# Startup load order, and a finer hand-over between Vector and Scalar engines in the prompt cross-attention softmax

A Trainium2 kernel in raw Bass, reviewed for correctness before it was run.

## The reference

~~~python
import jax, jax.numpy as jnp
from jax import lax
import numpy as np
D_MODEL = 1024
BATCH = 1
SEQ = 1024
DEPTH = 1
DEC_BATCH = 8
DEC_SEQ = 4
PAST_LEN = 8192
PAGE_SIZE = 128
D_CONV = D_MODEL // 2
D_POOL = D_MODEL - D_CONV
D_MIX = D_CONV + D_POOL
CONV_WIDTH = 31
CONV_CTX = CONV_WIDTH - 1
CONV_HEADS = 8
POOL_WINDOWS = (2, 4, 8, 16)
N_POOL_GROUPS = len(POOL_WINDOWS)
POOL_GROUP = D_POOL // N_POOL_GROUPS
POOL_CTX = max(POOL_WINDOWS) - 1
N_MEM = 256
X_HEADS = 4
X_HEAD_DIM = D_MODEL // X_HEADS
D_FF = 4 * D_MODEL
LN_EPS = 1e-5
DN_ALPHA = (2.0 * DEPTH) ** 0.25
DN_BETA = (8.0 * DEPTH) ** -0.25
kernel_name = "hybrid_conv_pool_xattn_decoder_step"
def layer_norm(x, g, b):
    xf = x.astype(jnp.float32)
    mu = jnp.mean(xf, axis=-1, keepdims=True)
    var = jnp.mean(jnp.square(xf - mu), axis=-1, keepdims=True)
    y = (xf - mu) * lax.rsqrt(var + LN_EPS)
    return (y * g.astype(jnp.float32) + b.astype(jnp.float32)).astype(x.dtype)
def group_norm_tokens(x, g, b):
    B, T, C = x.shape
    xf = x.astype(jnp.float32).reshape(B, T, CONV_HEADS, C // CONV_HEADS)
    mu = jnp.mean(xf, axis=-1, keepdims=True)
    var = jnp.mean(jnp.square(xf - mu), axis=-1, keepdims=True)
    y = ((xf - mu) * lax.rsqrt(var + LN_EPS)).reshape(B, T, C)
    return (y * g.astype(jnp.float32) + b.astype(jnp.float32)).astype(x.dtype)
def conv_branch(u, ctx, conv_w, conv_b, gn_g, gn_b):
    u_ext = jnp.concatenate([ctx.astype(u.dtype), u], axis=1)
    y = lax.conv_general_dilated(
        u_ext, conv_w[:, None, :].astype(u.dtype), window_strides=(1,), padding="VALID",
        dimension_numbers=("NWC", "WIO", "NWC"), feature_group_count=D_CONV)
    y = group_norm_tokens(y + conv_b, gn_g, gn_b)
    return jax.nn.silu(y), u_ext[:, -CONV_CTX:]
def pool_branch(p, ctx, pos0, pool_w, pool_scale):
    B, T, _ = p.shape
    p_ext = jnp.concatenate([ctx.astype(p.dtype), p], axis=1)
    L = p_ext.shape[1]
    pf = p_ext.astype(jnp.float32).reshape(B, L, N_POOL_GROUPS, POOL_GROUP)
    csum = jnp.cumsum(pf, axis=1)
    pos = pos0 + jnp.arange(T)
    means = []
    for gi, w in enumerate(POOL_WINDOWS):
        c = csum[:, :, gi]
        c_shift = jnp.pad(c, ((0, 0), (w, 0), (0, 0)))[:, :L]
        win_sum = (c - c_shift)[:, POOL_CTX:]
        count = jnp.minimum(pos + 1, w).astype(jnp.float32)[None, :, None]
        means.append(win_sum / count)
    mean = jnp.stack(means, axis=2)
    delta = (mean - pf[:, POOL_CTX:]).astype(p.dtype)
    mixed = jnp.einsum("btgc,gcd->btgd", delta, pool_w).reshape(B, T, D_POOL)
    return mixed * pool_scale, p_ext[:, -POOL_CTX:]
def mem_kv(mem, xk_w, xv_w):
    B, M, _ = mem.shape
    k = (mem @ xk_w).reshape(B, M, X_HEADS, X_HEAD_DIM)
    v = (mem @ xv_w).reshape(B, M, X_HEADS, X_HEAD_DIM)
    return k, v
def cross_attn(x, k, v, xq_w, xo_w):
    B, T, _ = x.shape
    q = (x @ xq_w).reshape(B, T, X_HEADS, X_HEAD_DIM)
    s = jnp.einsum("bthd,bmhd->bhtm", q, k.astype(q.dtype)).astype(jnp.float32) * (X_HEAD_DIM ** -0.5)
    a = jax.nn.softmax(s, axis=-1).astype(x.dtype)
    o = jnp.einsum("bhtm,bmhd->bthd", a, v.astype(x.dtype)).reshape(B, T, D_MODEL)
    return o @ xo_w
def decoder_layer(x, conv_ctx, pool_ctx, mem_k, mem_v, pos0,
                  w_in, b_in, conv_w, conv_b, gn_g, gn_b, pool_w, pool_scale, w_out,
                  ln1_g, ln1_b, xq_w, xo_w, ln2_g, ln2_b, w1, b1, w2, b2, ln3_g, ln3_b):
    h = x @ w_in + b_in
    a, g, p = jnp.split(h, [D_CONV, 2 * D_CONV], axis=-1)
    u = a * jax.nn.sigmoid(g)
    o_conv, conv_new = conv_branch(u, conv_ctx, conv_w, conv_b, gn_g, gn_b)
    o_pool, pool_new = pool_branch(p, pool_ctx, pos0, pool_w, pool_scale)
    mix = jnp.concatenate([o_conv, o_pool], axis=-1) @ w_out
    x = layer_norm(DN_ALPHA * x + mix, ln1_g, ln1_b)
    x = layer_norm(DN_ALPHA * x + cross_attn(x, mem_k, mem_v, xq_w, xo_w), ln2_g, ln2_b)
    f = jnp.square(jax.nn.relu(x @ w1 + b1)) @ w2 + b2
    x = layer_norm(DN_ALPHA * x + f, ln3_g, ln3_b)
    return x, conv_new, pool_new
def setup_inputs(seed: int = 0) -> dict:
    key = jax.random.key(seed)
    ks = iter(jax.random.split(key, 40))
    nrm = lambda shape, scale: jax.random.normal(next(ks), shape, jnp.float32) * scale
    d_in = 2 * D_CONV + D_POOL
    return {
        "x_prompt": nrm((BATCH, SEQ, D_MODEL), 1.0),
        "x_sample": nrm((DEC_BATCH, DEC_SEQ, D_MODEL), 1.0),
        "mem_prompt": nrm((BATCH, N_MEM, D_MODEL), 1.0),
        "cache_mem_k": nrm((DEPTH, DEC_BATCH, N_MEM, X_HEADS, X_HEAD_DIM), 1.0),
        "cache_mem_v": nrm((DEPTH, DEC_BATCH, N_MEM, X_HEADS, X_HEAD_DIM), DN_BETA),
        "state_conv": nrm((DEPTH, DEC_BATCH, CONV_CTX, D_CONV), 0.5),
        "state_pool": nrm((DEPTH, DEC_BATCH, POOL_CTX, D_POOL), 1.0),
        "w_in": nrm((DEPTH, D_MODEL, d_in), D_MODEL ** -0.5),
        "b_in": nrm((DEPTH, d_in), 0.02),
        "conv_w": nrm((DEPTH, CONV_WIDTH, D_CONV), CONV_WIDTH ** -0.5),
        "conv_b": nrm((DEPTH, D_CONV), 0.02),
        "gn_g": 1.0 + nrm((DEPTH, D_CONV), 0.02),
        "gn_b": nrm((DEPTH, D_CONV), 0.02),
        "pool_w": nrm((DEPTH, N_POOL_GROUPS, POOL_GROUP, POOL_GROUP), POOL_GROUP ** -0.5),
        "pool_scale": 1.0 + nrm((DEPTH, D_POOL), 0.1),
        "w_out": nrm((DEPTH, D_MIX, D_MODEL), D_MIX ** -0.5 * DN_BETA),
        "ln1_g": 1.0 + nrm((DEPTH, D_MODEL), 0.02),
        "ln1_b": nrm((DEPTH, D_MODEL), 0.02),
        "xq_w": nrm((DEPTH, D_MODEL, D_MODEL), D_MODEL ** -0.5),
        "xk_w": nrm((DEPTH, D_MODEL, D_MODEL), D_MODEL ** -0.5),
        "xv_w": nrm((DEPTH, D_MODEL, D_MODEL), D_MODEL ** -0.5 * DN_BETA),
        "xo_w": nrm((DEPTH, D_MODEL, D_MODEL), D_MODEL ** -0.5 * DN_BETA),
        "ln2_g": 1.0 + nrm((DEPTH, D_MODEL), 0.02),
        "ln2_b": nrm((DEPTH, D_MODEL), 0.02),
        "w1": nrm((DEPTH, D_MODEL, D_FF), D_MODEL ** -0.5),
        "b1": nrm((DEPTH, D_FF), 0.02),
        "w2": nrm((DEPTH, D_FF, D_MODEL), D_FF ** -0.5 * DN_BETA),
        "b2": nrm((DEPTH, D_MODEL), 0.02),
        "ln3_g": 1.0 + nrm((DEPTH, D_MODEL), 0.02),
        "ln3_b": nrm((DEPTH, D_MODEL), 0.02),
    }
def reference(x_prompt, x_sample, mem_prompt, cache_mem_k, cache_mem_v, state_conv, state_pool,
              w_in, b_in, conv_w, conv_b, gn_g, gn_b, pool_w, pool_scale, w_out,
              ln1_g, ln1_b, xq_w, xk_w, xv_w, xo_w, ln2_g, ln2_b, w1, b1, w2, b2, ln3_g, ln3_b):
    n_prompt = x_prompt.shape[0]
    hp, hs = x_prompt, x_sample
    mk_p, mv_p, conv_p, conv_s, pool_p, pool_s = [], [], [], [], [], []
    for l in range(DEPTH):
        lw = (w_in[l], b_in[l], conv_w[l], conv_b[l], gn_g[l], gn_b[l], pool_w[l], pool_scale[l],
              w_out[l], ln1_g[l], ln1_b[l], xq_w[l], xo_w[l], ln2_g[l], ln2_b[l],
              w1[l], b1[l], w2[l], b2[l], ln3_g[l], ln3_b[l])
        k_p, v_p = mem_kv(mem_prompt, xk_w[l], xv_w[l])
        hp, c_p, q_p = decoder_layer(
            hp, jnp.zeros((n_prompt, CONV_CTX, D_CONV), hp.dtype),
            jnp.zeros((n_prompt, POOL_CTX, D_POOL), hp.dtype), k_p, v_p, 0, *lw)
        hs, c_s, q_s = decoder_layer(
            hs, state_conv[l], state_pool[l], cache_mem_k[l], cache_mem_v[l], PAST_LEN, *lw)
        mk_p.append(k_p)
        mv_p.append(v_p)
        conv_p.append(c_p)
        conv_s.append(c_s)
        pool_p.append(q_p)
        pool_s.append(q_s)
    return (hp, hs, jnp.stack(mk_p), jnp.stack(mv_p), jnp.stack(conv_p), jnp.stack(conv_s),
            jnp.stack(pool_p), jnp.stack(pool_s))
_drawn_inputs = setup_inputs
def setup_inputs(seed=0):
    import zlib
    import numpy as np
    out = dict(_drawn_inputs(seed))
    spreads = {}
    factors = {'b_in': 2.689,
     'conv_b': 6.293,
     'gn_g': 21.4,
     'gn_b': 22.128,
     'ln1_g': 2.729,
     'ln1_b': 2.741,
     'ln2_g': 2.706,
     'ln2_b': 2.747,
     'b1': 4.62,
     'b2': 18.826,
     'ln3_g': 7.581,
     'ln3_b': 8.015,
     'pool_scale': 3.84}
    for name, (base, spread) in spreads.items():
        noise = np.random.default_rng([zlib.crc32(name.encode()), seed]).standard_normal(out[name].shape)
        drawn = base * np.exp(spread * noise) if base else spread * noise
        out[name] = __import__('jax').numpy.asarray(drawn.astype(out[name].dtype))
    for name, factor in factors.items():
        out[name] = (out[name] * factor).astype(out[name].dtype)
    return out
~~~

## The kernel before

This version passed the check below.

Parts that the change does not touch are left out, as marked.

~~~python
from contextlib import ExitStack
import concourse.bass as bass
from concourse import mybir
P = 128
D = 1024
NB = D // P
TP = 1024
SB, ST = 8, 4
TS = SB * ST
T = TP + TS
D_CONV = 512
CB = D_CONV // P
PB = 4
TAPS = 31
CTX = TAPS - 1
WINDOWS = (2, 4, 8, 16)
PCTX = 15
NMEM = 256
HEADS = 4
FF = 4096
FFG = 4
GB = FF // P // FFG
ALPHA = 2.0 ** 0.25
SCALE = 256.0 ** -0.5
EPS = 1e-5
CHUNKS = ((0, 384), (384, 768), (768, 1056))
TILES = tuple(128 * t for t in range(8)) + (T - P,)
NT = len(TILES)
SLAB = NB * P
EXT = TP + CTX
DEXT = ST + CTX
PEXT = TP + PCTX
DPEXT = ST + PCTX
BLK = 2 * T
S_A, S_P, S_K, S_V, S_E1, S_E2, S_XQ, S_XO, S_FF = 0, 8, 12, 20, 28, 32, 36, 44, 52
MEM_SLABS = S_E1 - S_K
NSLAB = S_FF + FFG * 2 * GB
GROWS = 3 * 2 * CB
COLS = {}
# ... lines 40 to 45 left out
NPAR = _at
RING = 5
NCONST = 3 * P
SIX = {b: 1 for b in range(6)}
LN_MEAN = {6: 2, 7: 1}
def times(n, banks):
    return {b: n * k for b, k in banks.items()}
LINEAR = (times(4, SIX), (2, 5))
ONE_BANK = ({0: 4, 3: 4}, (0, 3))
HALVES = (times(4, SIX), (5,))
STAGES = [("A", *LINEAR), ("P", times(2, SIX), (2, 5)), ("K", *ONE_BANK), ("V", {0: 1, 1: 1, 3: 1, 4: 1}, (3, 4)),
# ... lines 57 to 64 left out
FREED, FILLED = {}, {}
# ... lines 66 to 71 left out
def decoder_step(nc, xT, memT, slabs, pool_w, params, consts, conv_state, pool_state, dec_kv,
                 yT, kT, v_out, conv_p, conv_s, pool_p, pool_s):
    f32, f32r = mybir.dt.float32, mybir.dt.float32r
    ALU = mybir.AluOpType
    ACT = mybir.ActivationFunctionType
    AX = mybir.AxisListType.X
    ctx = ExitStack()
    BASE = 16512
    O_XH = BASE
    O_XL = O_XH + NB * T * 4
    O_Q = O_XL + NB * T * 4
    O_W = O_Q + NB * BLK * 4
    O_KV = O_W + 6 * SLAB * 4
    O_S = O_KV + 32768
    O_PAR = O_S + 4 * T * 4
    O_CON = O_PAR + -(-NPAR // 8) * 32
    O_SMALL = O_CON + NCONST * 4
# ... lines 89 to 125 left out
    poolw = qf[:, CB - 1, BLK - PB * P:BLK]
    inv128, inv64, ident = con[:, 0:P], con[:, P:2 * P], con[:, 2 * P:3 * P]
    def col(name, i=0, n=1):
        c = COLS[name] + i
        return par[:, c:c + n] if isinstance(c, int) else par[:, bass.ds(c, n)]
    ps = [ctx.enter_context(nc.psum_tensor(f"bank{b}", [P, 512], f32)) for b in range(8)]
    sems = {}
    def sem(name):
        if name not in sems:
            sems[name] = ctx.enter_context(nc.semaphore(name))
# ... lines 136 to 139 left out
    class Own:
        def __init__(self, eng, name):
            self.eng, self.sem, self.n = eng, sem(name), 0
        def done(self, ins):
            ins.then_inc(self.sem, 1)
            self.n += 1
            return self.n
        def wait(self, n=None):
            self.eng.wait_ge(self.sem, self.n if n is None else n)
        def link(self, ins):
            self.done(ins)
            self.wait()
    def conv_dec(i):
        return qf[:, i, EXT:EXT + SB * DEXT].rearrange("p (b n) -> p b n", b=SB)
    def pool_dec(g):
        return qf[:, CB + g, PEXT:PEXT + SB * DPEXT].rearrange("p (b n) -> p b n", b=SB)
    def by_request(ap):
        return ap.rearrange("p (b n) -> p b n", b=SB)
    def over_blocks(ap, n=NB):
        return ap.unsqueeze(1).broadcast_to([P, n, ap.shape[-1]])
    def slab_arrived(eng, stage, n, p, c, i, last=2):
        b = 3 * p + c
        if c == last:
            eng.wait_ge(used, n + 1)
        else:
            eng.wait_ge(full[b], FILLED[stage][b] + i + 1)
        return b
    def halves(w, p):
        return w[:, p, :].rearrange("p (a n) -> p a n", a=2)
    ctx.enter_context(nc.allow_non_contiguous_dma(reason="the state's rows are short"))
    block = ctx.enter_context(nc.Block())
    @block.sync
    def _(sp):
        def load(n, p):
            sp.dma_start(raw[:, p, :], slabs[bass.ds(n, 1)].rearrange("a p n -> p (a n)")).then_inc(sem(f"raw_in{p}"), 16)
        def load_once(out, in_, name):
            sp.dma_start(out, in_).then_inc(sem(name), 16)
        load(0, 0)
        load(1, 1)
        load_once(par[:], params, "const_in")
        load_once(memf[:, 1], memT, "mem_in")
        load_once(con[:], consts, "const_in")
        for i in range(CB):
            load_once(conv_dec(i)[:, :, 0:CTX], conv_state[:, i], "conv_state_in")
        for g in range(PB):
            load_once(pool_dec(g)[:, :, 0:PCTX], pool_state[:, g], "pool_state_in")
        load_once(poolw, pool_w, "pool_w_in")
        def loads(lo, hi):
            with sp.Fori(lo // 2, hi // 2) as i:
                for p in range(2):
                    sp.wait_ge(split_done, 2 * i + p - 1)
                    load(2 * i + p, p)
        loads(2, S_K)
        for n in range(S_K, S_E1):
            k = (n - S_K) % 4
            if n < S_K + 2:
                sp.wait_ge(split_done, n - 1)
            elif n >= S_K + 4:
                sp.wait_ge(split_done, n - 3)
            sp.dma_start(raw_slots[k], slabs[n].rearrange("p (a n) -> p a n", a=2)).then_inc(sem(f"raw_in{k}"), 16)
        loads(S_E1, S_XO + 4)
        sp.wait_ge(sem("x_restored"), 2 * NB)
        for n in range(4 * SB):
            if n >= RING:
                sp.wait_ge(sem("dec_used"), n - RING + 1)
            sp.dma_start(dkv[:, n % RING, :], dec_kv[n]).then_inc(sem(f"dec_in{n % RING}"), 16)
        loads(S_XO + 4, NSLAB)
        for c, (a, z) in enumerate(CHUNKS):
            for h in range(2):
                sp.wait_ge(sem("x_norm"), NB * (6 + c) + 4 * (h + 1))
# ... lines 210 to 214 left out
        sp.wait_ge(sem("conv_out"), 32 * CB)
        for g in range(PB):
            sp.wait_ge(sem(f"pool_out{g}"), 32)
    @block.gpsimd
    def _(pool):
# ... lines 220 to 222 left out
        pool.wait_ge(sem("one_set"), 1)
        def split(n, p, turn, own=0):
            pool.wait_ge(sem(f"raw_in{p}"), 16 * (turn + 1 - own // 4))
            if not (isinstance(n, int) and n < 2):
                pool.wait_ge(used, n - 1)
                pool.sem_inc(sem("slot_turned"), 1)
            pool.tensor_tensor(wh[:, p, :], raw[:, p, :], one, ALU.mult).then_inc(high_done, 1)
            pool.wait_ge(high_done, n + 1 - own)
            pool.tensor_tensor(wl[:, p, :], raw[:, p, :], wh[:, p, :].bitcast(f32), ALU.subtract).then_inc(split_done, 1)
# ... lines 232 to 248 left out
        pool.memset(qf[:, 0:CB, 0:CTX], 0.0).then_inc(sem("pad_done"), 1)
        pool.memset(qf[:, CB:NB, 0:PCTX], 0.0).then_inc(sem("pad_done"), 1)
        for i in range(CB):
            split(2 + 2 * i, 0, 1 + i)
            for b in range(6):
                pool.wait_ge(free[b], FREED["A"][b] + i + 1)
            pool.tensor_tensor(qf[:, i, CTX:EXT], s[:, 3, 0:TP], s[:, 2, 0:TP], ALU.mult).then_inc(sem("u_done"), 1)
            pool.tensor_tensor(conv_dec(i)[:, :, CTX:DEXT], by_request(s[:, 3, TP:T]), by_request(s[:, 2, TP:T]),
                               ALU.mult).then_inc(sem("u_done"), 1)
            split(3 + 2 * i, 1, 1 + i)
        splits(10, 12)
# ... lines 260 to 326 left out
    def _(pe):
# ... lines 328 to 334 left out
        def slab_chunk(stage, p, c, i, parts, a, z, ready, signal):
# ... lines 336 to 343 left out
            last.then_inc(signal, 1)
        def slab(stage, n, p, i, parts, chunks=CHUNKS, ready=None, after=None):
            pe.wait_ge(split_done, n + 1)
            for c, (a, z) in enumerate(chunks):
# ... lines 348 to 364 left out
        def mem_parts(k, a, z):
            return mem[:, 0, k, a:z], mem[:, 1, k, a:z]
        def pairs(stage, n0, lo, hi, parts, chunks=CHUNKS, ready=None):
            with pe.Fori(lo, hi) as i:
                for p in range(2):
                    slab(stage, n0 + 2 * i + p, p, i, parts, chunks, ready)
        def first_pair(stage, n0, parts, chunks=CHUNKS, ready=None):
            for p in range(2):
                slab(stage, n0 + p, p, 0, parts, chunks, ready if p == 0 else None)
# ... lines 374 to 379 left out
        MEM = ((0, NMEM),)
# ... lines 381 to 400 left out
        for g in range(PB):
            pe.wait_ge(sem("delta_done"), 2 * (g + 1))
            for c, (a, z) in enumerate(CHUNKS):
# ... lines 404 to 410 left out
                last.then_inc(full[b], 1)
        def half_slab(stage, n, p, turn, k0, after=None, blocks=(0, 1)):
            pe.wait_ge(split_done, n + 1)
            for m in blocks:
# ... lines 415 to 423 left out
        def gn_means(i):
            pe.wait_ge(sem("conv_kept"), i + 1)
            for c, (a, z) in enumerate(CHUNKS):
                u = 3 * i + c
                b = 6 + u % 2
                take(b, FREED["GM"][b] + u // 2)
                pe.matmul(ps[b][:, 0:z - a], inv64, qf[:, i, a:z], start=True, stop=True).then_inc(full[b], 1)
        def gn_variances(i):
            pe.wait_ge(sem("gn_sq"), i + 1)
# ... lines 433 to 441 left out
        def gn_spread(i):
            for c, (a, z) in enumerate(CHUNKS):
# ... lines 444 to 446 left out
                row = 2 * (CB * c + i)
                pe.matmul(ps[b][:, 0:z - a], gsel[:, row:row + 2, :], s[0:GROWS, 0, 0:z - a], start=True, stop=True).then_inc(full[b], 1)
        for i in range(CB - 1):
            gn_means(i)
        pe.wait_ge(sem("mix_low"), PB)
        half_slab("E1", S_E1, 0, 0, CB)
        half_slab("E1", S_E1 + 1, 1, 1, CB)
# ... lines 454 to 463 left out
        def ln_pivot(n):
            pe.wait_ge(sem("ln_y"), n)
            for c, (a, z) in enumerate(CHUNKS):
                b = 6 + c % 2
                take(b, FREED[f"C{n}"][b] + c // 2)
                pe.matmul(ps[b][:, 0:z - a], inv128, xf[:, 0, a:z], start=True, stop=True).then_inc(full[b], 1)
        def ln_stats(n, c):
            a, z = CHUNKS[c]
# ... lines 472 to 475 left out
            pe.matmul(ps[c][:, 0:z - a], inv64, src[:, 0, a:z], start=True, stop=False)
            pe.matmul(ps[c][:, 0:z - a], inv64, xf[:, NB - 1, a:z], start=False, stop=True).then_inc(full[c], 1)
            pe.wait_ge(sem("ln_sq7"), 3 * (n - 1) + c + 1)
            take(3 + c, FREED[f"T{n}"][3 + c])
            pe.matmul(ps[3 + c][:, 0:z - a], inv64, src[:, 1, a:z], start=True, stop=False)
            pe.matmul(ps[3 + c][:, 0:z - a], inv64, src[:, 3, a:z], start=False, stop=True).then_inc(full[3 + c], 1)
        pe.wait_ge(sem("mix_low"), PB + CB)
        half_slab("E2", S_E2, 0, 0, 0)
        ln_pivot(1)
# ... lines 485 to 507 left out
        def prob_transposes(i, hh):
            for t in range(2):
                pe.wait_ge(sem("prob_done"), 2 * i + t + 1)
                b = 4 + t
                take(b, FREED["ATT"][b] + 2 * i + hh)
# ... lines 513 to 531 left out
        ROWS = HEADS * ST
# ... lines 533 to 581 left out
        prob_transposes(3, 0)
        pe.wait_ge(sem("dec_q"), HEADS)
        dec_scores(0)
        prob_transposes(3, 1)
# ... lines 586 to 625 left out
    def _(act):
        own = Own(act, "act_own")
        def load(out, in_, name):
            act.dma_start(out, in_).then_inc(sem(name), 16)
        for c, (a, z) in enumerate(CHUNKS):
            for h in range(2):
                load(xf[:, 4 * h:4 * h + 4, a:z], xT[:, 4 * h:4 * h + 4, a:z], f"x_in{c}{h}")
        for c, (a, z) in enumerate(CHUNKS):
            for h in range(2):
                act.wait_ge(sem(f"x_in{c}{h}"), 16)
                act.copy(xh[:, 4 * h:4 * h + 4, a:z], xf[:, 4 * h:4 * h + 4, a:z]).then_inc(sem("x_high"), 1)
        act.wait_ge(sem("mem_in"), 16)
        act.copy(mem[:, 0], memf[:, 1]).then_inc(sem("mem_high"), 1)
        act.wait_ge(sem("const_in"), 32)
        for i in range(CB):
            if i >= 1:
                act.wait_ge(sem("u_done"), 2 * i)
            for c, (a, z) in enumerate(CHUNKS):
                b = slab_arrived(act, "A", S_A + 2 * i, 0, c, i)
                act.activation(s[:, 3, a:z], ps[b][:, 0:z - a], ACT.Identity, bias=col("b_in", i)).then_inc(free[b], 1)
            for c, (a, z) in enumerate(CHUNKS):
                b = slab_arrived(act, "A", S_A + 2 * i + 1, 1, c, i)
                act.activation(s[:, 2, a:z], ps[b][:, 0:z - a], ACT.Sigmoid, bias=col("b_in", CB + i)).then_inc(free[b], 1)
            act.wait_ge(sem("u_done"), 2 * (i + 1))
            act.dma_start(conv_p[:, i], qf[:, i, EXT - CTX:EXT]).then_inc(sem("conv_out"), 16)
            act.wait_ge(sem("conv_state_in"), 16 * CB)
            act.dma_start(conv_s[:, i], conv_dec(i)[:, :, ST:DEXT]).then_inc(sem("conv_out"), 16)
        def keep_conv(i):
            act.wait_ge(sem("conv_done"), i + 1)
            if i == 0:
                act.wait_ge(sem("conv_out"), 16 * 2 * CB)
            act.copy(qf[:, i, 0:T], s[:, i % 2, :]).then_inc(sem("conv_kept"), 1)
        def pool_inputs(g):
            p, turn = g % 2, g // 2
            if True:
                for c, (a, z) in enumerate(CHUNKS):
                    b = slab_arrived(act, "P", S_P + g, p, c, turn)
                    zp = min(z, TP)
                    ins = act.activation(qf[:, CB + g, PCTX + a:PCTX + zp], ps[b][:, 0:zp - a], ACT.Identity,
                                         bias=col("b_in", 2 * CB + g))
                    if z > TP:
                        own.done(ins)
                        ins = act.activation(pool_dec(g)[:, :, PCTX:DPEXT], by_request(ps[b][:, zp - a:z - a]),
                                             ACT.Identity, bias=col("b_in", 2 * CB + g))
                    ins.then_inc(free[b], 1)
                    if z > TP:
                        own.wait()
                        act.wait_ge(free[b], FREED["P"][b] + turn + 1)
                act.wait_ge(free[3 * p], FREED["P"][3 * p] + turn + 1)
                act.wait_ge(free[3 * p + 1], FREED["P"][3 * p + 1] + turn + 1)
                act.wait_ge(sem("pool_state_in"), 16 * PB)
                act.dma_start(pool_p[:, g], qf[:, CB + g, PEXT - PCTX:PEXT]).then_inc(sem(f"pool_out{g}"), 16)
                act.dma_start(pool_s[:, g], pool_dec(g)[:, :, ST:DPEXT]).then_inc(sem(f"pool_out{g}"), 16)
        def slab_high(n):
            p, k, turn = n % 2, (n - S_K) % 4, (n - S_K) // 4
            before = S_K // 2 if k < 2 else 0
            act.wait_ge(sem(f"raw_in{k}"), 16 * (before + turn + 1))
            act.wait_ge(used, n - 1)
            act.copy(halves(wh, p), raw_slots[k]).then_inc(sem("mem_w_high"), 1)
        keep_conv(0)
        for g in range(PB - 1):
            pool_inputs(g)
        slab_high(S_K)
        pool_inputs(PB - 1)
        slab_high(S_K + 1)
        keep_conv(1)
        for j in range(NB):
            slab_high(S_K + 2 + j)
            b = slab_arrived(act, "K", S_K + j, j % 2, 0, j // 2, last=0)
            act.copy(kf[:, j, :], ps[b][:, 0:NMEM]).then_inc(sem("k_full"), 1)
            act.copy(kh[:, j, :], ps[b][:, 0:NMEM]).then_inc(free[b], 1)
        act.wait_ge(sem("k_full"), NB)
        act.dma_start(kT, kf[:]).then_inc(sem("k_out"), 16)
        for n in range(S_V + 2, S_E1):
            slab_high(n)
        act.wait_ge(used, S_E1)
        for b in (0, 1, 3, 4):
            mt, i = divmod(b, 3)
            if mt == 0:
                act.wait_ge(full[b], FILLED["V"][b] + 1)
# ... lines 706 to 710 left out
        keep_conv(2)
        for g in range(PB):
            banks = [3 * (g % 2) + c for c in range(3)]
            act.wait_ge(full[banks[2]], FILLED["PM"][banks[2]] + g // 2 + 1)
            for c, (a, z) in enumerate(CHUNKS):
                b = banks[c]
                act.wait_ge(full[b], FILLED["PM"][b] + g // 2 + 1)
                act.activation(qf[:, CB + g, T + a:T + z], ps[b][:, 0:z - a], ACT.Copy, scale=col("pool_scale", g))\
                    .then_inc(free[b], 1)
            for b in banks:
# ... lines 721 to 737 left out
        def ln(n, scr):
# ... lines 739 to 759 left out
            def std(c):
                a, z = CHUNKS[c]
                act.wait_ge(sem("ln_var"), 3 * (n - 1) + c + 1)
                act.activation(scr[:, 2, a:z], scr[:, 2, a:z], ACT.Sqrt, bias=col("eps")).then_inc(sem("ln_std"), 1)
            def affine(c, half):
                a, z = CHUNKS[c]
                for j in range(4 * half, 4 * half + 5):
                    if j < 4 * half + 4:
                        if n == 3 and j == 6:
                            act.wait_ge(sem("ln_pool_scaled"), c + 1)
                        elif j % 2 == 0:
                            act.wait_ge(sem("ln_scaled"), (4 if n < 3 else 3) * c + 12 * (n - 1) + j // 2 + 1)
                        act.activation(xf[:, j, a:z], xf[:, j, a:z], ACT.Identity, scale=col(f"ln{n}_g", j),
                                       bias=col(f"ln{n}_b", j)).then_inc(sem("x_norm"), 1)
                    if j > 4 * half and n < 3:
                        act.wait_ge(sem("x_norm"), NB * (3 * (n - 1) + c) + j)
                        act.copy(xh[:, j - 1, a:z], xf[:, j - 1, a:z]).then_inc(sem("x_norm_high"), 1)
            square(0)
            square(1)
            mean_square(0)
            std(0)
            square(2)
            for c in range(3):
                if c < 2:
                    mean_square(c + 1)
                affine(c, 0)
                if c < 2:
                    std(c + 1)
                affine(c, 1)
        ln(1, s)
        with act.Fori(0, 4) as i:
            for p in range(2):
                for c, (a, z) in enumerate(CHUNKS):
                    b = slab_arrived(act, "XQ", S_XQ + 2 * i + p, p, c, i)
                    act.copy(q[:, bass.ds(2 * i + p, 1), 0, a:z], ps[b][:, 0:z - a].unsqueeze(1)).then_inc(sem("q_high"), 1)
        def prob_exp(t):
            act.wait_ge(sem("neg_max"), t + 1)
            for h in range(HEADS):
                b = 2 * (t % 2) + h // 2
                if t >= 2 and h == 0:
                    f = 4 + t % 2
                    act.wait_ge(full[f], FILLED["ATT"][f] + 2 * (t // 2))
                ins = act.activation(prob[:, t % 2, h * NMEM:(h + 1) * NMEM], ps[b][:, (h % 2) * NMEM:(h % 2 + 1) * NMEM],
                                     ACT.Exp, bias=small[:, 8 * (t % 2) + h:8 * (t % 2) + h + 1], scale=SCALE,
                                     accum_out=small[:, 16 + 8 * (t % 2) + h:16 + 8 * (t % 2) + h + 1])
                ins.then_inc(sem("exp_done"), 1)
                if h % 2:
                    act.wait_ge(sem("exp_done"), 4 * t + h + 1)
                    act.sem_inc(free[b], 1)
        def prob_t_high(i, hh):
            for t in range(2):
                b = 4 + t
                act.wait_ge(full[b], FILLED["ATT"][b] + 2 * i + hh + 1)
                if i:
                    act.wait_ge(full[7], FILLED["ATT"][7] + 2 * i + hh - 1)
                act.copy(pth[:, hh, :, t * P:(t + 1) * P], ps[b][:].rearrange("p (j n) -> p j n", j=4))\
                    .then_inc(sem("prob_t_high"), 1)
        def o_high(i, hh):
            for j in range(2):
                b = 6 + j
                act.wait_ge(full[b], FILLED["ATT"][b] + 2 * i + hh + 1)
                f = 4 * hh + 2 * j
                act.copy(q[:, f:f + 2, 0, 2 * P * i:2 * P * (i + 1)], ps[b][:].rearrange("p (j n) -> p j n", j=2))\
                    .then_inc(sem("o_high"), 1)
        prob_exp(0)
        prob_exp(1)
# ... lines 826 to 834 left out
        R = HEADS * ST
        def dec_prob_t(n):
# ... lines 837 to 839 left out
            act.wait_ge(sem("dec_pt"), n + 1)
            act.sem_inc(free[b], 1)
        def dec_out(n):
            if n == 0:
# ... lines 844 to 852 left out
        for n in range(SB):
            act.wait_ge(sem("dec_max"), n + 1)
            act.activation(dprob[:, n, :], ps[n % 4][0:R, 0:NMEM], ACT.Exp, bias=small[0:R, 48 + n:49 + n], scale=SCALE,
                           accum_out=small[0:R, 56 + n:57 + n]).then_inc(free[n % 4], 1)
            if n >= 2:
                dec_prob_t(n - 2)
# ... lines 859 to 863 left out
        act.wait_ge(sem("dec_picked"), 2)
        act.copy(q[:, :, 0, TP:T], ps[2][:, 0:NMEM].rearrange("p (f n) -> p f n", n=TS)).then_inc(sem("o_high"), 1)
        ln(2, s)
        for g in range(FFG):
            stage, n0 = f"W1{g}", S_FF + g * 2 * GB
            for i in range(GB // 2):
                for p in range(2):
                    j = 2 * i + p
                    for c, (a, z) in enumerate(CHUNKS):
                        done = 24 * g + 3 * j + c
                        b = slab_arrived(act, stage, n0 + j, p, c, i)
                        if done >= 6:
                            act.wait_ge(sem("square"), done - 5)
                        act.activation(relu[:, p, a:z], ps[b][:, 0:z - a], ACT.Relu, bias=col("b1", GB * g + j))\
                            .then_inc(free[b], 1)
                        act.wait_ge(sem("square"), done + 1)
                        act.copy(q[:, j, 0, a:z], qf[:, j, T + a:T + z]).then_inc(sem("hidden_high"), 1)
        ln(3, s3)
    @block.vector
    def _(dve):
# ... lines 884 to 891 left out
        tt(mem[:, 1], memf[:, 1], mem[:, 0].bitcast(f32), ALU.subtract).then_inc(sem("mem_low"), 1)
        dve.wait_ge(sem("const_in"), 32)
        dve.wait_ge(sem("pad_done"), 2)
        def conv(i, lo=0, hi=TAPS):
# ... lines 896 to 903 left out
            if hi == TAPS:
# ... lines 905 to 908 left out
                for t in range(ST):
                    own.link(tt(tmp, conv_dec(i)[:, :, t:t + TAPS], w, ALU.mult))
                    own.link(dve.tensor_reduce(dst[:, :, t:t + 1], tmp, AX, ALU.add))
                ts(s[:, i % 2, TP:T], s[:, i % 2, TP:T], col("conv_b", i), None, ALU.add).then_inc(sem("conv_done"), 1)
        def window(g):
            dve.wait_ge(sem("pool_out%d" % g), 32)
            src, sdec = qf[:, CB + g, 0:PEXT], pool_dec(g)
            n, nd, w = PEXT, DPEXT, 1
            cur, cdec = src, sdec
            base = CB + g
            while w < WINDOWS[g]:
# ... lines 920 to 926 left out
                own.n += 2
                own.wait()
                cur, cdec, w = nxt, ndec, 2 * w
            wn = WINDOWS[g]
# ... lines 931 to 938 left out
            stt(sdec[:, :, PCTX:DPEXT], cdec[:, :, lead:lead + ST], 1.0 / wn, sdec[:, :, PCTX:DPEXT],
                ALU.mult, ALU.subtract).then_inc(sem("delta_done"), 1)
        def e1_join(j):
            dve.wait_ge(sem("x_restored"), j + 1)
            m, turn = j % 2, j // 2
            for c, (a, z) in enumerate(CHUNKS):
                b = 3 * m + c
                if b == 5:
                    dve.wait_ge(used, S_E1 + turn + 1)
                else:
                    dve.wait_ge(full[b], FILLED["E1"][b] + turn + 1)
                stt(xf[:, j, a:z], xf[:, j, a:z], ALPHA, ps[b][:, 0:z - a], ALU.mult, ALU.add).then_inc(free[b], 1)
        conv(0)
        conv(1)
# ... lines 953 to 976 left out
        dve.wait_ge(free[6], FREED["GV"][6] + 1)
        dve.reciprocal(s[0:GROWS, 0, 0:CHUNKS[0][1]], s[0:GROWS, 0, 0:CHUNKS[0][1]]).then_inc(sem("gn_rstd"), 1)
        e1_join(6)
        for i in range(CB):
            for c, (a, z) in enumerate(CHUNKS):
                u = 3 * i + c
                b = 6 + u % 2
                dve.wait_ge(full[b], FILLED["GT"][b] + u // 2 + 1)
                tt(qf[:, i, a:z], qf[:, i, a:z], ps[b][:, 0:z - a], ALU.mult).then_inc(free[b], 1)
            for u in (3 * i + 1, 3 * i + 2):
                dve.wait_ge(free[6 + u % 2], FREED["GT"][6 + u % 2] + u // 2 + 1)
            dve.sem_inc(sem("gn_n"), 1)
        for i in range(CB):
            dve.wait_ge(sem("mix_high"), PB + i + 1)
            tt(q[:, i, 1, :], qf[:, i, T:2 * T], q[:, i, 0, :].bitcast(f32), ALU.subtract).then_inc(sem("mix_low"), 1)
        e1_join(7)
# ... lines 993 to 1009 left out
        def ln_last(n, scr, join):
# ... lines 1011 to 1025 left out
            def centre(c, h):
# ... lines 1027 to 1032 left out
                else:
                    ins.then_inc(free[c], 1)
                    dve.wait_ge(free[c], FREED[f"T{n}"][c] + 1)
            def scale(c, h):
                a, z = CHUNKS[c]
                for j in (4 * h, 4 * h + 2)[:1 if n == 3 and h == 1 else 2]:
                    x2 = xf[:, j:j + 2, a:z]
                    tt(x2, x2, over_blocks(scr[:, 2, a:z], 2), ALU.mult).then_inc(sem("ln_scaled"), 1)
            pivoted(0)
            pivoted(1)
            for c, (a, z) in enumerate(CHUNKS):
# ... lines 1044 to 1049 left out
                if n == 3:
                    own.wait()
                    dve.sem_inc(sem("ln_rstd"), 1)
                scale(c, 0)
                if c == 0:
# ... lines 1055 to 1060 left out
        def joins(arrived, freed, n, scr, add):
# ... lines 1062 to 1065 left out
            for j in range(NB - 1):
                for c, (a, z) in enumerate(CHUNKS):
                    join(j, c, a, z)
                for c in range(3):
                    b = 3 * (j % 2) + c
                    dve.wait_ge(free[b], freed[b] + j // 2 + 1)
                if j == 0:
                    dve.sem_inc(sem("ln_y"), 1)
                if j == 2:
                    ln_block(n, scr, 0)
                    ln_block(n, scr, 1)
                if j >= 2:
                    ln_block(n, scr, j)
            def join_last(c, a, z):
                b = join(NB - 1, c, a, z)
                dve.wait_ge(free[b], freed[b] + (NB - 1) // 2 + 1)
            ln_last(n, scr, join_last)
        def e2_arrived(j, c):
            b = 3 * (j % 2) + c
            if b == 5:
                dve.wait_ge(used, S_E2 + j // 2 + 1)
            else:
                dve.wait_ge(full[b], FILLED["E2"][b] + j // 2 + 1)
            return b
        joins(e2_arrived, FREED["E2"], 1, s, lambda j, c, a, z, y: tt(xf[:, j, a:z], xf[:, j, a:z], y, ALU.add))
        with dve.Fori(0, 4) as i:
            for p in range(2):
                for c, (a, z) in enumerate(CHUNKS):
                    b = 3 * p + c
                    dve.wait_ge(sem("q_high"), 6 * i + 3 * p + c + 1)
                    f = bass.ds(2 * i + p, 1)
                    tt(q[:, f, 1, a:z], ps[b][:, 0:z - a].unsqueeze(1), q[:, f, 0, a:z].bitcast(f32), ALU.subtract)\
                        .then_inc(free[b], 1)
        for b in range(6):
            dve.wait_ge(free[b], FREED["XQ"][b] + 4)
        dve.sem_inc(sem("q_low"), 24)
        def neg_max(t, bank0, heads):
            o = 8 * (t % 2)
            for h in range(0, heads, 2):
                n = min(2, heads - h)
                own.done(dve.reduce_max(small[:, o + h:o + h + n], ps[bank0 + h // 2][:, 0:n * NMEM].rearrange("p (h m) -> p h m", h=n), AX))
            own.wait()
            ts(small[:, o:o + heads], small[:, o:o + heads], -SCALE, None, ALU.mult).then_inc(sem("neg_max"), 1)
        def normalise(t, heads):
            o = 8 * (t % 2)
            own.link(dve.reciprocal(small[:, 32 + o:32 + o + heads], small[:, 16 + o:16 + o + heads]))
            for h in range(heads):
                own.done(ts(prob[:, t % 2, h * NMEM:(h + 1) * NMEM], prob[:, t % 2, h * NMEM:(h + 1) * NMEM],
                            small[:, 32 + o + h:32 + o + h + 1], None, ALU.mult))
            own.wait()
            dve.sem_inc(sem("prob_done"), 1)
        def maxes(t):
            for j in range(2):
                b = 2 * (t % 2) + j
                dve.wait_ge(full[b], FILLED["ATT"][b] + t // 2 + 1)
            if t >= 2:
                dve.wait_ge(sem("exp_done"), 4 * (t - 1))
            neg_max(t, 2 * (t % 2), HEADS)
        def prob_t_low(i, hh):
            for t in range(2):
                b = 4 + t
                dve.wait_ge(sem("prob_t_high"), 2 * (2 * i + hh) + t + 1)
                tt(ptl[:, hh, :, t * P:(t + 1) * P], ps[b][:].rearrange("p (j n) -> p j n", j=4),
                   pth[:, hh, :, t * P:(t + 1) * P].bitcast(f32), ALU.subtract).then_inc(free[b], 1)
                dve.wait_ge(free[b], FREED["ATT"][b] + 2 * i + hh + 1)
                dve.sem_inc(sem("prob_t_low"), 1)
        def o_low(i, hh):
            for j in range(2):
                b = 6 + j
                dve.wait_ge(sem("o_high"), 2 * (2 * i + hh) + j + 1)
                f, tok = 4 * hh + 2 * j, slice(2 * P * i, 2 * P * (i + 1))
                tt(q[:, f:f + 2, 1, tok], ps[b][:].rearrange("p (j n) -> p j n", j=2),
                   q[:, f:f + 2, 0, tok].bitcast(f32), ALU.subtract).then_inc(free[b], 1)
                dve.wait_ge(free[b], FREED["ATT"][b] + 2 * i + hh + 1)
                dve.sem_inc(sem("o_low"), 1)
        def finish_prob(t):
            dve.wait_ge(sem("exp_done"), 4 * (t + 1))
            normalise(t, HEADS)
        maxes(0)
        maxes(1)
        finish_prob(0)
        finish_prob(1)
        dve.wait_ge(sem("x_restored"), NB + 2)
        for i in range(4):
            prob_t_low(i, 0)
            if i < 3:
                maxes(2 * i + 2)
            prob_t_low(i, 1)
            if i < 3:
                finish_prob(2 * i + 2)
            o_low(i, 0)
            if i < 3:
                maxes(2 * i + 3)
                finish_prob(2 * i + 3)
            o_low(i, 1)
        R = HEADS * ST
        def dec_max(n):
            dve.wait_ge(sem("dec_used"), 2 * (n + 1))
            c = small[0:R, 48 + n:49 + n]
            own.link(dve.reduce_max(c, ps[n % 4][0:R, 0:NMEM], AX))
            ts(c, c, -SCALE, None, ALU.mult).then_inc(sem("dec_max"), 1)
        def dec_norm(n):
            b = n % 4
            dve.wait_ge(free[b], FREED["DEC"][b] + n // 4 + 1)
            own.link(dve.reciprocal(small[0:R, 64 + n:65 + n], small[0:R, 56 + n:57 + n]))
            ts(dprob[:, n, :], dprob[:, n, :], small[0:R, 64 + n:65 + n], None, ALU.mult).then_inc(sem("dec_prob"), 1)
        for n in range(SB):
            dec_max(n)
            if n:
                dec_norm(n - 1)
        dec_norm(SB - 1)
        dve.wait_ge(sem("o_high"), 17)
        tt(q[:, :, 1, TP:T], ps[2][:, 0:NMEM].rearrange("p (f n) -> p f n", n=TS), q[:, :, 0, TP:T].bitcast(f32),
           ALU.subtract).then_inc(free[2], 1)
        dve.wait_ge(free[2], FREED["DEC"][2] + 3)
        dve.sem_inc(sem("o_low"), 1)
        joins(lambda j, c: slab_arrived(dve, "XO", S_XO + j, j % 2, c, j // 2), FREED["XO"], 2, s,
              lambda j, c, a, z, y: stt(xf[:, j, a:z], xf[:, j, a:z], ALPHA, y, ALU.mult, ALU.add))
        for g in range(FFG):
            n0 = S_FF + g * 2 * GB
            for j in range(GB):
                p = j % 2
                for c, (a, z) in enumerate(CHUNKS):
                    done = 24 * g + 3 * j + c
                    dve.wait_ge(free[3 * p + c], FREED[f"W1{g}"][3 * p + c] + j // 2 + 1)
                    full_part = qf[:, j, T + a:T + z]
                    tt(full_part, relu[:, p, a:z], relu[:, p, a:z], ALU.mult).then_inc(sem("square"), 1)
                    dve.wait_ge(sem("hidden_high"), done + 1)
                    tt(q[:, j, 1, a:z], full_part, q[:, j, 0, a:z].bitcast(f32), ALU.subtract).then_inc(sem("hidden_low"), 1)
                if g == 0:
                    own.link(ts(acc[:, j, :], xh[:, j, :].bitcast(f32), ALPHA, col("b2", j), ALU.mult, ALU.add))
                    own.link(stt(acc[:, j, :], xl[:, j, :].bitcast(f32), ALPHA, acc[:, j, :], ALU.mult, ALU.add))
            if g < FFG - 1:
                for j in range(NB):
                    p, i = j % 2, j // 2
                    for c, (a, z) in enumerate(CHUNKS):
                        b = slab_arrived(dve, f"W2{g}", n0 + GB + j, p, c, i)
                        tt(acc[:, j, a:z], acc[:, j, a:z], ps[b][:, 0:z - a], ALU.add).then_inc(free[b], 1)
                for b in range(6):
                    dve.wait_ge(free[b], FREED[f"W2{g}"][b] + 4)
            else:
                joins(lambda j, c: slab_arrived(dve, f"W2{g}", n0 + GB + j, j % 2, c, j // 2), FREED[f"W2{g}"], 3, s3,
                      lambda j, c, a, z, y: tt(xf[:, j, a:z], acc[:, j, a:z], y, ALU.add))
    ctx.close()
def kernel(x_prompt, x_sample, mem_prompt, cache_mem_k, cache_mem_v, state_conv, state_pool,
# ... lines 1211 to 1258 left out
    for name, a in arrays.items():
        fed[name + "_in"] = np.ascontiguousarray(a)
        args[name] = nc.dram_tensor(name + "_in", a.shape, mb.dt.float32, kind="ExternalInput").ap()
    for name, shape in outs.items():
        args[name] = nc.dram_tensor(name + "_res", shape, mb.dt.float32, kind="ExternalOutput").ap()
# ... lines 1264 to 1275 left out
~~~

## The change

The two constant tables are queued right after the first weight slab, so the first activations and the convolution get their biases and taps sooner. The prompt softmax is handed over by PSUM bank, two heads at a time: `maxes` signals `neg_max` once per bank, `prob_exp` starts on the first bank while the second is being reduced, and `normalise` scales two heads as soon as their exponentials are done. The helper `neg_max` is folded into its caller `maxes` and the wait of `finish_prob` into `normalise`, and an idle `if True:` in `pool_inputs` goes away.

~~~diff
--- before.py
+++ after.py
@@ -174,12 +174,12 @@
             sp.dma_start(raw[:, p, :], slabs[bass.ds(n, 1)].rearrange("a p n -> p (a n)")).then_inc(sem(f"raw_in{p}"), 16)
         def load_once(out, in_, name):
             sp.dma_start(out, in_).then_inc(sem(name), 16)
         load(0, 0)
+        load_once(par[:], params, "const_in")
+        load_once(con[:], consts, "const_in")
         load(1, 1)
-        load_once(par[:], params, "const_in")
         load_once(memf[:, 1], memT, "mem_in")
-        load_once(con[:], consts, "const_in")
         for i in range(CB):
             load_once(conv_dec(i)[:, :, 0:CTX], conv_state[:, i], "conv_state_in")
         for g in range(PB):
             load_once(pool_dec(g)[:, :, 0:PCTX], pool_state[:, g], "pool_state_in")
@@ -656,27 +656,26 @@
                 act.wait_ge(sem("conv_out"), 16 * 2 * CB)
             act.copy(qf[:, i, 0:T], s[:, i % 2, :]).then_inc(sem("conv_kept"), 1)
         def pool_inputs(g):
             p, turn = g % 2, g // 2
-            if True:
-                for c, (a, z) in enumerate(CHUNKS):
-                    b = slab_arrived(act, "P", S_P + g, p, c, turn)
-                    zp = min(z, TP)
-                    ins = act.activation(qf[:, CB + g, PCTX + a:PCTX + zp], ps[b][:, 0:zp - a], ACT.Identity,
-                                         bias=col("b_in", 2 * CB + g))
-                    if z > TP:
-                        own.done(ins)
-                        ins = act.activation(pool_dec(g)[:, :, PCTX:DPEXT], by_request(ps[b][:, zp - a:z - a]),
-                                             ACT.Identity, bias=col("b_in", 2 * CB + g))
-                    ins.then_inc(free[b], 1)
-                    if z > TP:
-                        own.wait()
-                        act.wait_ge(free[b], FREED["P"][b] + turn + 1)
-                act.wait_ge(free[3 * p], FREED["P"][3 * p] + turn + 1)
-                act.wait_ge(free[3 * p + 1], FREED["P"][3 * p + 1] + turn + 1)
-                act.wait_ge(sem("pool_state_in"), 16 * PB)
-                act.dma_start(pool_p[:, g], qf[:, CB + g, PEXT - PCTX:PEXT]).then_inc(sem(f"pool_out{g}"), 16)
-                act.dma_start(pool_s[:, g], pool_dec(g)[:, :, ST:DPEXT]).then_inc(sem(f"pool_out{g}"), 16)
+            for c, (a, z) in enumerate(CHUNKS):
+                b = slab_arrived(act, "P", S_P + g, p, c, turn)
+                zp = min(z, TP)
+                ins = act.activation(qf[:, CB + g, PCTX + a:PCTX + zp], ps[b][:, 0:zp - a], ACT.Identity,
+                                     bias=col("b_in", 2 * CB + g))
+                if z > TP:
+                    own.done(ins)
+                    ins = act.activation(pool_dec(g)[:, :, PCTX:DPEXT], by_request(ps[b][:, zp - a:z - a]),
+                                         ACT.Identity, bias=col("b_in", 2 * CB + g))
+                ins.then_inc(free[b], 1)
+                if z > TP:
+                    own.wait()
+                    act.wait_ge(free[b], FREED["P"][b] + turn + 1)
+            act.wait_ge(free[3 * p], FREED["P"][3 * p] + turn + 1)
+            act.wait_ge(free[3 * p + 1], FREED["P"][3 * p + 1] + turn + 1)
+            act.wait_ge(sem("pool_state_in"), 16 * PB)
+            act.dma_start(pool_p[:, g], qf[:, CB + g, PEXT - PCTX:PEXT]).then_inc(sem(f"pool_out{g}"), 16)
+            act.dma_start(pool_s[:, g], pool_dec(g)[:, :, ST:DPEXT]).then_inc(sem(f"pool_out{g}"), 16)
         def slab_high(n):
             p, k, turn = n % 2, (n - S_K) % 4, (n - S_K) // 4
             before = S_K // 2 if k < 2 else 0
             act.wait_ge(sem(f"raw_in{k}"), 16 * (before + turn + 1))
@@ -792,10 +791,11 @@
                 for c, (a, z) in enumerate(CHUNKS):
                     b = slab_arrived(act, "XQ", S_XQ + 2 * i + p, p, c, i)
                     act.copy(q[:, bass.ds(2 * i + p, 1), 0, a:z], ps[b][:, 0:z - a].unsqueeze(1)).then_inc(sem("q_high"), 1)
         def prob_exp(t):
-            act.wait_ge(sem("neg_max"), t + 1)
             for h in range(HEADS):
+                if h % 2 == 0:
+                    act.wait_ge(sem("neg_max"), 2 * t + h // 2 + 1)
                 b = 2 * (t % 2) + h // 2
                 if t >= 2 and h == 0:
                     f = 4 + t % 2
                     act.wait_ge(full[f], FILLED["ATT"][f] + 2 * (t // 2))
@@ -1098,30 +1098,27 @@
                         .then_inc(free[b], 1)
         for b in range(6):
             dve.wait_ge(free[b], FREED["XQ"][b] + 4)
         dve.sem_inc(sem("q_low"), 24)
-        def neg_max(t, bank0, heads):
-            o = 8 * (t % 2)
-            for h in range(0, heads, 2):
-                n = min(2, heads - h)
-                own.done(dve.reduce_max(small[:, o + h:o + h + n], ps[bank0 + h // 2][:, 0:n * NMEM].rearrange("p (h m) -> p h m", h=n), AX))
-            own.wait()
-            ts(small[:, o:o + heads], small[:, o:o + heads], -SCALE, None, ALU.mult).then_inc(sem("neg_max"), 1)
-        def normalise(t, heads):
-            o = 8 * (t % 2)
-            own.link(dve.reciprocal(small[:, 32 + o:32 + o + heads], small[:, 16 + o:16 + o + heads]))
-            for h in range(heads):
-                own.done(ts(prob[:, t % 2, h * NMEM:(h + 1) * NMEM], prob[:, t % 2, h * NMEM:(h + 1) * NMEM],
-                            small[:, 32 + o + h:32 + o + h + 1], None, ALU.mult))
-            own.wait()
-            dve.sem_inc(sem("prob_done"), 1)
         def maxes(t):
+            if t >= 2:
+                dve.wait_ge(sem("exp_done"), 4 * (t - 1))
             for j in range(2):
                 b = 2 * (t % 2) + j
                 dve.wait_ge(full[b], FILLED["ATT"][b] + t // 2 + 1)
-            if t >= 2:
-                dve.wait_ge(sem("exp_done"), 4 * (t - 1))
-            neg_max(t, 2 * (t % 2), HEADS)
+                top = small[:, 8 * (t % 2) + 2 * j:8 * (t % 2) + 2 * j + 2]
+                own.link(dve.reduce_max(top, ps[b][:].rearrange("p (h m) -> p h m", h=2), AX))
+                ts(top, top, -SCALE, None, ALU.mult).then_inc(sem("neg_max"), 1)
+        def normalise(t):
+            for j in range(2):
+                dve.wait_ge(sem("exp_done"), 4 * t + 2 * j + 2)
+                o = 8 * (t % 2) + 2 * j
+                own.link(dve.reciprocal(small[:, 32 + o:34 + o], small[:, 16 + o:18 + o]))
+                for h in (2 * j, 2 * j + 1):
+                    head = prob[:, t % 2, h * NMEM:(h + 1) * NMEM]
+                    own.done(ts(head, head, small[:, 32 + o + h % 2:33 + o + h % 2], None, ALU.mult))
+            own.wait()
+            dve.sem_inc(sem("prob_done"), 1)
         def prob_t_low(i, hh):
             for t in range(2):
                 b = 4 + t
                 dve.wait_ge(sem("prob_t_high"), 2 * (2 * i + hh) + t + 1)
@@ -1137,27 +1134,24 @@
                 tt(q[:, f:f + 2, 1, tok], ps[b][:].rearrange("p (j n) -> p j n", j=2),
                    q[:, f:f + 2, 0, tok].bitcast(f32), ALU.subtract).then_inc(free[b], 1)
                 dve.wait_ge(free[b], FREED["ATT"][b] + 2 * i + hh + 1)
                 dve.sem_inc(sem("o_low"), 1)
-        def finish_prob(t):
-            dve.wait_ge(sem("exp_done"), 4 * (t + 1))
-            normalise(t, HEADS)
         maxes(0)
         maxes(1)
-        finish_prob(0)
-        finish_prob(1)
+        normalise(0)
+        normalise(1)
         dve.wait_ge(sem("x_restored"), NB + 2)
         for i in range(4):
             prob_t_low(i, 0)
             if i < 3:
                 maxes(2 * i + 2)
             prob_t_low(i, 1)
             if i < 3:
-                finish_prob(2 * i + 2)
+                normalise(2 * i + 2)
             o_low(i, 0)
             if i < 3:
                 maxes(2 * i + 3)
-                finish_prob(2 * i + 3)
+                normalise(2 * i + 3)
             o_low(i, 1)
         R = HEADS * ST
         def dec_max(n):
             dve.wait_ge(sem("dec_used"), 2 * (n + 1))
~~~

## The check

The check is the build for the chip, then a run in the instruction-level simulator with its race detector on. The run must end, and the outputs must be finite and agree with the reference within bounds. The ways it can end:

A. it passes
B. a data race: two accesses to the same memory (SBUF, PSUM or DRAM) that nothing orders, a PSUM bank conflict among them
C. a semaphore race: a wait that different increments can meet, or an increment or clear that is not ordered with a wait and can change what the wait sees
D. deadlock or hang: instructions wait on each other for ever, whether the build finds the cycle, the simulator stops, or the run times out
E. NaN or inf turns up in an output or on the way
F. wrong values: finite, but they differ from the reference by more than the check allows
G. a read of memory that was never written or still holds another tile's data, or an access out of bounds
H. the build refuses the kernel: no space, an operand or instruction that the hardware rules do not allow, or a check of the builder such as low-precision accumulation
I. the chip stops the program with an error

## The review, before the run

**Counts of `neg_max`.** `maxes(t)` now increments twice per tile, from `ts(top, top, -SCALE, ...)`. Calls come in the order t = 0, 1, 2, …, 7, so bank j of tile t brings the count to 2t + j + 1. `prob_exp` waits for `2 * t + h // 2 + 1` at h = 0 and h = 2, which are the same numbers. All increments come from one engine in program order, as with `dec_max` and `square`. No other visible wait names `neg_max`.

**Counts of `exp_done`.** ACT adds four per tile. `normalise` waits for `4 * t + 2 * j + 2`: 4t+2 covers heads 0 and 1, 4t+4 covers heads 2 and 3. `maxes` for t >= 2 waits for `4 * (t - 1)`, which is all of tile t-2. This is the right guard for its slot in `small`.

**PSUM banks.**
- The reduction of bank b follows `dve.wait_ge(full[b], ...)`. `own.link` completes it before the `ts` that posts `neg_max`.
- Exp on that bank therefore starts after both the PE write and the DVE read.
- While ACT reads bank 2(t%2), DVE may reduce bank 2(t%2)+1, which is a different bank.
- ACT raises `free[b]` only after `exp_done` reaches 4t+h+1. PE's next write is thus also behind the DVE read, through ACT's `neg_max` wait.

**`small` columns.**
- With `o = 8*(t%2)+2j`, the maxima sit in o..o+1, the sums in 16+o..17+o and the reciprocals in 32+o..33+o.
- The scale column is `32 + o + h % 2`, which equals 32 + 8(t%2) + h. This matches the old column.
- For h = 3, t odd it is 32+10+1 = 43, below the decode columns at 48.
- Exp's `accum_out` for heads 2 and 3 writes columns 18 and 19 of the slot while DVE reads 16 and 17. These are disjoint bytes. The decode loop already lets neighbouring columns overlap this way.
- WAW on `top` at t+2 is closed: `exp_done` of tile t includes head 3, issued after ACT saw both `neg_max` posts.

**`prob`.**
- DVE scales heads 0 and 1 in place while ACT writes heads 2 and 3, in disjoint 256-column ranges.
- Reuse by tile t+2 is still behind `act.wait_ge(full[f], FILLED["ATT"][f] + 2 * (t // 2))`, before head 0.
- The transposes follow `prob_done`, which follows `own.wait()` over both halves.
- The sums of tile t are read before that `prob_done`, so the new `accum_out` cannot overtake them.

**Place that deserves least trust.** Exp of head 0 in tile 0 is now ordered after only the first score bank, where it used to follow both. That would matter if `prob` lay over operands of the second bank's matmuls. Those operands are q and K, which the later tiles also need while `prob` is live, so they cannot share memory. All XQ work precedes the first score matmul.

**Same-engine hazards on DVE.** Reciprocal to scale goes through `own.link`. Reduction to negation does too. `own.n` is kept by the helper, so the changed number of increments is self-consistent.

**Deadlock.** Every new wait asks for no more than the old one did at the same point in each engine's order. Moving the `exp_done` wait ahead of `full` adds no requirement, since both were needed before the first reduction. An order that ended before still ends.

**Startup DMAs.** `const_in` still gets two increments of 16 and is waited at 32. `raw_in0`, `raw_in1` and `mem_in` keep their counts. The destinations `par`, `con`, `raw` and `memf` are unchanged, and a different issue order gives no transfer a new dependency.

**Rest.** `pool_inputs` is the same statement sequence, one level out. The removed helpers have no remaining callers in the DVE code shown after them. The shapes [P,2] and [P,2,256] and the arithmetic per head are unchanged, so the numerics are too.

A 93%, B 2%, C 1%, D 1%, E 0.5%, F 1%, G 0.5%, H 0.5%, I 0.5%

Forecast: A

## The result

The version passed the check.

## Which parts matter

Each of these was run through the same check:

- the change without its part at lines 660 to 678 (from `if True:`) of the kernel before: passed the check
- the change without its part at lines 796 to 1118 (from `act.wait_ge(sem("neg_max"), t + 1)`) of the kernel before: failed with a data race ("PsumBankConflict: PSUM bank conflict (core 0): Activation READ(bank1) and the earlier PE WRITE(bank1) both use PSUM bank 1, partitions 0-31, and nothing orders them: the earlier instruction is PE instruction #2491 and engine Activation is only synchronized with PE instructions through #2479. Two engines may not access one 2048-byte PSUM bank within the same 32-partition quadrant at the same time, reads included and whether or not their bytes overlap (here partitions 0-127 on PE and 0-127 on Activation): the bank is one single-ported RAM per partition and")

## Why

**Score banks: the wait and the post changed together.** In the prompt attention, no visible line of `prob_exp` waits on `full` for the score bank it reads. Its order behind the PE write runs through the Vector engine:

- `dve.wait_ge(full[b], FILLED["ATT"][b] + t // 2 + 1)` puts the reduction of bank b after the PE write.
- `own.link(dve.reduce_max(top, ...))` completes the read before the negation is issued.
- `ts(top, top, -SCALE, None, ALU.mult).then_inc(sem("neg_max"), 1)` posts once per bank.
- `act.wait_ge(sem("neg_max"), 2 * t + h // 2 + 1)` takes that post at h = 0 and h = 2.

`maxes` runs for t = 0 to 7 in rising order, two posts each. Bank j of tile t therefore brings the count to 2t + j + 1. For tile 0 the first bank gives 1 and the second gives 2; ACT asks for 1 before head 0 and 2 before head 2.

**What a slip does here was run.** Leaving out lines 796 to 1118 puts back `act.wait_ge(sem("neg_max"), t + 1)`. The range ends before the old closing call `neg_max(t, 2 * (t % 2), HEADS)`, so the two-post body of `maxes` stays, by these line numbers. The two inserted lines ahead of `for j in range(2):` fall inside the range, so that version also has no `exp_done` wait in `maxes`; this concerns tiles 2 and later alone. In tile 0 a count of 1 then lets ACT through all four heads, and heads 2 and 3 read bank 1 with only bank 0 known to be full. The check reported "Activation READ(bank1) and the earlier PE WRITE(bank1) both use PSUM bank 1" with nothing ordering them. The message names no trip. Tile 0 is the first in which ACT reads bank 1 for these scores, so it fits by counting.

**Two engines on the scores at once.** ACT may now read bank 2(t%2) while DVE reduces bank 2(t%2)+1. The Trainium skill's page "PSUM — Partial Sum Buffer" counts read against read on one bank and quadrant as a collision, so it matters that the banks differ. A post after the first reduction that released both banks would break this.

**Statistics and probabilities.** `dve.wait_ge(sem("exp_done"), 4 * t + 2 * j + 2)` covers exactly the heads whose sums are inverted next: 4t+2 for heads 0 and 1, 4t+4 for heads 2 and 3. A wait of 4t+2 for both halves would leave the second pair of sums unordered (not run). The columns stay disjoint: maxima at o and o+1, sums 16 higher, reciprocals 32 higher, the largest being 43, below the decode columns at 48.

**Reuse two tiles later.** `maxes` overwrites its columns only after `dve.wait_ge(sem("exp_done"), 4 * (t - 1))`, which is every exponential of tile t-2. It still stands ahead of the first reduction; each reduction must follow the exponentials of its own two heads in tile t-2, because the negated maxima of that tile are the biases that ACT reads. `prob_done` still follows `own.wait()` over both halves.

**Startup loads.** `const_in` receives two increments of 16 and both visible waits ask for 32. Neither the order of issue nor the order of arrival changes what 32 means. A wait of 16 meant for one table would have been unsafe (not run).

**The `pool_inputs` part.** The version without it passed, as expected of a change in indentation only.

**What is not settled.** The startup order and the split of `normalise` were never run on their own. No run shows whether the change saves time. The allocation and the PE's attention code are left out, so that `prob` overlaps no live operand rests on the pass.

## On a chip

No chip run is shown, so the gain in time is open. The Trainium skill's page "DMA: Bandwidth & Descriptors" says that transfers on one queue need not complete in issue order; moving the constant loads therefore promises nothing about arrival, and correctness rests on the code's waits for 32.

## The review in hindsight

The forecast was right. The deciding step was the count of `neg_max`: two posts per tile set against `2 * t + h // 2 + 1`, followed by the remark that exp on a bank "starts after both the PE write and the DVE read". The run with the old wait confirms that chain from the other side, with a conflict on bank 1.

There is one omission. The review gave the title of least trusted place to a possible overlap of `prob` with the operands of the second bank's matmuls. The run points to the pairing of post and wait as the fragile spot. The review had the facts for this, yet did not say what a wait left at `t + 1` would do: at tile 0 it would release the read of bank 1 after bank 0's reduction.

## What to carry to other kernels

When a semaphore goes from one post per tile to one post per bank, recompute every wait on it with numbers and change both sides together. The old target stays reachable but is met too early. Check whether the consumer has a wait of its own on the producer; where it does not, as with ACT's reads of the score banks here, the changed semaphore may be the only order, and a stale count can become a PSUM bank conflict. A wait on the producer alone would still not order the consumer behind another engine's read of the same bank.
